# A change to a kernel

A Trainium2 kernel in Tile for eight cores. Each change is traced through the code before it is run; then its result is given, and at the end why.

## The inputs

From the reference program:

~~~python
D_MODEL = 1024
BATCH = 1
SEQ = 256
DEPTH = 2
CTX_LEN = 256
GRID_W = 64
HEAD_DIM = 64
ROPE_BASE = 10000.0
BLOCK = 128
A_HEADS = 8
A_KV = 2
WINDOW = 128
B_HEADS = 8
B_KV = 2
LRU_WIDTH = D_MODEL
LRU_BLOCKS = 16
LRU_BLOCK_DIM = LRU_WIDTH // LRU_BLOCKS
CONV_W = 4
LRU_C = 8.0
D_FF = 4 * D_MODEL
N_BRANCH = 3
ALPHA = (2 * DEPTH) ** 0.25
BETA = (8 * DEPTH) ** -0.25
LN_EPS = 1e-5
RMS_EPS = 1e-6
NEG_INF = -1e30
IN_COLS = (A_HEADS + 2 * A_KV + B_HEADS + 2 * B_KV) * HEAD_DIM + 2 * LRU_WIDTH + N_BRANCH * D_MODEL
kernel_name = "hybrid_parallel_gated_dit_block"
_drawn_inputs = setup_float32
def setup_float32(seed: int = 0) -> dict:
    key = jax.random.key(0)
    ks = jax.random.split(key, 32)
    f32 = jnp.float32
    L = DEPTH
    bd = LRU_BLOCK_DIM
    def nrm(k, shape, scale):
        return jax.random.normal(k, shape, f32) * scale
    u = jax.random.uniform(ks[17], (L, 2, LRU_WIDTH), f32, 0.9, 0.999)
    p = u ** (1.0 / LRU_C)
    c_lam = jnp.log(p) - jnp.log1p(-p)
    return {
        "x": nrm(ks[0], (BATCH, SEQ, D_MODEL), 1.0),
        "c": nrm(ks[1], (BATCH, D_MODEL), 1.0),
        "ctx": nrm(ks[2], (BATCH, CTX_LEN, D_MODEL), 1.0),
        "c_ctx": nrm(ks[3], (D_MODEL,), 1.0),
        "w_ada": nrm(ks[4], (L, D_MODEL, 6 * D_MODEL), D_MODEL ** -0.5),
        "b_ada": nrm(ks[5], (L, 6 * D_MODEL), 0.02),
        "w_in": nrm(ks[6], (L, D_MODEL, IN_COLS), D_MODEL ** -0.5),
        "a_sink": nrm(ks[7], (L, A_HEADS), 0.5),
        "b_q_gain": 1.0 + nrm(ks[8], (L, HEAD_DIM), 0.02),
        "b_k_gain": 1.0 + nrm(ks[9], (L, HEAD_DIM), 0.02),
        "c_conv_w": nrm(ks[10], (L, CONV_W, LRU_WIDTH), CONV_W ** -0.5),
        "c_conv_b": nrm(ks[11], (L, LRU_WIDTH), 0.02),
        "c_wr": nrm(ks[12], (L, 2, LRU_BLOCKS, bd, bd), bd ** -0.5),
        "c_br": nrm(ks[13], (L, 2, LRU_WIDTH), 0.02),
        "c_wi": nrm(ks[14], (L, 2, LRU_BLOCKS, bd, bd), bd ** -0.5),
        "c_bi": nrm(ks[15], (L, 2, LRU_WIDTH), 0.02),
        "c_lam": c_lam,
        "w_br_a": nrm(ks[18], (L, A_HEADS * HEAD_DIM, D_MODEL), BETA * (A_HEADS * HEAD_DIM) ** -0.5),
        "w_br_b": nrm(ks[19], (L, B_HEADS * HEAD_DIM, D_MODEL), BETA * (B_HEADS * HEAD_DIM) ** -0.5),
        "w_br_c": nrm(ks[20], (L, LRU_WIDTH, D_MODEL), BETA * LRU_WIDTH ** -0.5),
        "w_out": nrm(ks[21], (L, D_MODEL, D_MODEL), BETA * D_MODEL ** -0.5),
        "ln1_g": 1.0 + nrm(ks[22], (L, D_MODEL), 0.02),
        "ln1_b": nrm(ks[23], (L, D_MODEL), 0.02),
        "w_ff1": nrm(ks[24], (L, D_MODEL, D_FF), D_MODEL ** -0.5),
        "w_ff2": nrm(ks[25], (L, D_FF, D_MODEL), BETA * D_FF ** -0.5),
        "ln2_g": 1.0 + nrm(ks[26], (L, D_MODEL), 0.02),
        "ln2_b": nrm(ks[27], (L, D_MODEL), 0.02),
    }
def setup_float32(seed=0):
    import zlib
    import numpy as np
    out = dict(_drawn_inputs(seed))
    spreads = {}
    factors = {'a_sink': 179.496,
     'b_q_gain': 30.032,
     'b_k_gain': 29.766,
     'c_conv_b': 3.864,
     'c_br': 51.4,
     'c_bi': 25.645}
    for name, (base, spread) in spreads.items():
        noise = np.random.default_rng([zlib.crc32(name.encode()), seed]).standard_normal(out[name].shape)
        drawn = base * np.exp(spread * noise) if base else spread * noise
        out[name] = __import__('jax').numpy.asarray(drawn.astype(out[name].dtype))
    for name, factor in factors.items():
        out[name] = (out[name] * factor).astype(out[name].dtype)
    return out
def setup_inputs():
    return {k: jnp.asarray(v).astype(jnp.bfloat16) for k, v in setup_float32(0).items()}
~~~

## The kernel

This version passes the check below.

~~~python
import numpy as np
import ml_dtypes
import concourse.bass as bass
from concourse import mybir
BF = mybir.dt.bfloat16
F32 = mybir.dt.float32
ALU = mybir.AluOpType
AF = mybir.ActivationFunctionType
AX = mybir.AxisListType
ALPHA = 4.0 ** 0.25
LN_EPS = 1e-5
RMS_EPS = 1e-6
GROUPS = [list(range(8))]
def input_shard_spec():
    A = ("core_a", "core_b", "hbm")
    return {
        "c_conv_w": (None, None, A), "c_conv_b": (None, A),
        "c_br": (None, None, A), "c_bi": (None, None, A), "c_lam": (None, None, A),
        "c_wr": (None, None, A, None, None), "c_wi": (None, None, A, None, None),
        "w_br_a": (None, None, A), "w_br_b": (None, None, A), "w_br_c": (None, None, A),
        "w_out": (None, None, A), "w_ff1": (None, None, A), "w_ff2": (None, A, None),
        "ln1_g": (None, A), "ln1_b": (None, A), "ln2_g": (None, A), "ln2_b": (None, A),
        "a_sink": (None, A),
    }
def _consts():
    p = np.arange(128)
    d = p % 64
    inv = 10000.0 ** (-np.arange(16, dtype=np.float32) / 16)
    t = np.arange(256)
    pos = np.where((d < 32)[:, None], (t // 64)[None, :], (t % 64)[None, :]).astype(np.float32)
    ang = pos * inv[d % 16][:, None].astype(np.float32)
    perm = np.zeros((128, 128), np.float32)
    for m in range(128):
        if m % 32 < 16:
            perm[m + 16, m] = -1.0
        else:
            perm[m - 16, m] = 1.0
    ones = np.ones((128, 128), np.float32)
    ones[64:128, 0:64] = 0.0
    c32 = np.concatenate([np.cos(ang), np.sin(ang), perm, ones], 1).astype(np.float32)
    q = np.arange(128)[:, None]
    j = np.arange(128)[None, :]
    m0 = np.where(j > q, -1e30, 0.0)
    m1 = np.where(j < q, -1e30, 0.0)
    sel = np.zeros((128, 8))
    sel[:, [0, 2, 5, 7]] = 1
    s32 = np.zeros((128, 256))
    s32[0:32:2, 0:128] = -1.0 / 1024
    s32[1:32:2, 128:256] = -1.0 / 1024
    one = np.ones((128, 128))
    c16 = np.concatenate([np.eye(128), m0, m1, sel, one, s32], 1).astype(ml_dtypes.bfloat16)
    return c32, c16
def kernel(tc, ins, outs):
    nc = tc.nc
    V, S, G, T = nc.vector, nc.scalar, nc.gpsimd, nc.tensor
    out = outs[0]
    from contextlib import ExitStack
    es = ExitStack()
    with es:
        wp = es.enter_context(tc.sbuf_pool(name="wp", bufs=1))
        kp = es.enter_context(tc.sbuf_pool(name="kp", bufs=2))
        ps = es.enter_context(tc.psum_pool(name="ps", bufs=6))
        pt = es.enter_context(tc.psum_pool(name="pt", bufs=2))
        def W(shape, dt, name):
            return wp.tile(shape, dt, name=name)
        NOSYNC = mybir.DependencyInfo(mybir.DependencyClass.NoSync, mybir.DependencyReason.DATA)
        cur = {"load": None, "prev": [], "now": []}
        GELU, LNEXP = "gelu_apprx_tanh_and_others", "natural_log_exp_and_others"
        def phase(name):
            ld = S.preload_act_table_set(name)
            for i in cur["now"]:
                tc.add_manual_dep(ld.ins, i.ins.name, NOSYNC)
            if cur["load"] is not None:
                tc.add_manual_dep(ld.ins, cur["load"].ins.name, NOSYNC)
            cur["load"], cur["now"] = ld, []
        def act(*a, **kw):
            i = S.activation(*a, **kw)
            if cur["load"] is not None:
                tc.add_manual_dep(i.ins, cur["load"].ins.name, NOSYNC)
            cur["now"].append(i)
            return i
        rb = {}
        for nm in ("yab", "yc", "m", "r1"):
            for s in range(2):
                rb[nm, 0, s] = W([128, 8, 256], BF, f"rb_{nm}{s}")
            rb[nm, 1, 1] = rb[nm, 0, 0]
        for s in range(2):
            rb["ff", 0, s] = rb["yab", 0, s]
            rb["r2", 0, s] = rb["yc", 0, s]
        rb["yc", 1, 1] = rb["yab", 0, 1]
        rb["ff", 1, 1] = rb["m", 0, 1]
        rb["out", 1, 1] = rb["r1", 0, 1]
        for nm in ("s1", "s2"):
            for s in range(2):
                rb[nm, 0, s] = W([32, 256], BF, f"rb_{nm}{s}")
            rb[nm, 1, 1] = rb[nm, 0, 0]
        md1 = W([128, 8, 4], F32, "md1")
        md2 = {i: W([128, 8, 4], BF, f"md2{i}") for i in (0, 2)}
        shared = []
        for t in list(rb.values()) + [md1, md2[0], md2[2]]:
            if not any(t is u for u in shared):
                shared.append(t)
        cc = es.enter_context(tc.collective(replica_groups=GROUPS, shared_outs=[t[:] for t in shared], sems=32))
        semi = [0]
        def send(dst, src, pat, how="repeat"):
            sem = cc.sems[semi[0]]
            semi[0] += 1
            inc = cc.remote_dma_broadcast_einops(dst[:], src, remote_sem=sem, **{how: pat})
            trig = cc.last_trigger
            cc.wait_inc(sem, inc, acquire=[dst[:]])
            return trig
        SYNC = mybir.DependencyInfo(mybir.DependencyClass.Sync, mybir.DependencyReason.DATA)
        def after(trig, *loads):
            for ld in loads:
                tc.add_manual_dep(ld.ins, trig.ins.name, SYNC)
        AGP = "R p f -> S p R f"
        dma = nc.sync.dma_start
        adma = nc.scalar.dma_start
        pid = nc.sync.partition_id()
        kv = pid // 4
        own = bass.ds(pid * 128, 128)
        c32n, c16n = _consts()
        c32d = nc.inline_tensor(c32n, name="c32d")
        c16d = nc.inline_tensor(c16n, name="c16d")
        c16 = W([128, c16n.shape[1]], BF, "c16")
        c32 = W([128, c32n.shape[1]], F32, "c32")
        ident = c16[:, 0:128]
        masks = [c16[:, 128:256], c16[:, 256:384]]
        sel = [c16[:, 384:388], c16[:, 388:392]]
        ones16 = c16[:, 392:520]
        cosT, sinT, perm, ones = c32[:, 0:256], c32[:, 256:512], c32[:, 512:640], c32[:, 640:768]
        selmu, sele2 = c16[0:32, 520:648], c16[0:32, 648:776]
        onesb = ones[64:128, :]
        vr = W([64, 128], BF, "vr")
        crow = W([32, 128], BF, "crow")
        V.memset(vr[:], 1.0)
        V.memset(crow[:], 0.0)
        adma(out=crow[0:8, :], in_=ins["c_ctx"].rearrange("(k c) -> k c", c=128))
        adma(out=crow[8:16, :], in_=ins["c"].rearrange("o (k c) -> (o k) c", c=128))
        adma(out=c16[:], in_=c16d[:, :])
        wada = {}
        def alloc_ada(l):
            wada[l, False] = wp.tile([128, 8, 2, 128], BF, name="wadaA")
            wada[l, True] = wp.tile([128, 8, 4, 128], BF, name="wadaB")
        def load_ada(l, js):
            t = wada[l, js[0] > 1]
            v = ins["w_ada"][l].rearrange("(k p) (j c) -> p k j c", p=128, j=6)
            return [dma(out=t[:, :, j - 2 if j > 1 else j, :], in_=v[:, :, j, own]) for j in js]
        alloc_ada(0)
        load_ada(0, (1, 0))
        dma(out=crow[16:28, :], in_=ins["b_ada"].rearrange("l (j c) -> (l j) c", c=1024)[:, own])
        xn = wp.tile([128, 4, 1024], BF, name="xnw1")
        dma(out=xn[:, 0:2, :], in_=ins["ctx"][0].rearrange("(t p) c -> p t c", p=128))
        dma(out=xn[:, 2:4, :], in_=ins["x"][0].rearrange("(t p) c -> p t c", p=128))
        dma(out=vr[0:8, :], in_=ins["c_conv_w"].rearrange("l k c -> (l k) c"))
        dma(out=vr[8:10, :], in_=ins["c_conv_b"][:, :])
        dma(out=vr[10:14, :], in_=ins["c_br"].rearrange("l k c -> (l k) c"))
        dma(out=vr[14:18, :], in_=ins["c_bi"].rearrange("l k c -> (l k) c"))
        dma(out=vr[18:22, :], in_=ins["c_lam"].rearrange("l k c -> (l k) c"))
        win, wbrab, wbrc, wout, w1, w2 = [{} for _ in range(6)]
        def win_src(l):
            w = ins["w_in"][l]
            return (w[:, 1536:6656].rearrange("(k p) (t c) -> p k t c", p=128, t=5),
                    w[:, 0:1536].rearrange("(k p) (t c) -> p k t c", p=128, t=2))
        def load_wide(l, b):
            return dma(out=win[l][:, :, 384 + 128 * b:512 + 128 * b], in_=win_src(l)[0][:, :, b, own])
        def load_head(l, i):
            off = pid * 64 if i == 0 else kv * 64 + (512, 640)[i - 1]
            return [dma(out=win[l][:, :, 128 * i + 64 * b:128 * i + 64 * b + 64], in_=win_src(l)[1][:, :, b, bass.ds(off, 64)])
                    for b in range(2)]
        def load_br(l):
            wbrab[l] = W([128, 8, 128], BF, "wbrab")
            a = dma(out=wbrab[l][0:64], in_=ins["w_br_a"][l].rearrange("(h p) c -> p h c", p=64))
            b = dma(out=wbrab[l][64:128], in_=ins["w_br_b"][l].rearrange("(h p) c -> p h c", p=64))
            wbrc[l] = W([128, 8, 128], BF, "wbrc")
            c = dma(out=wbrc[l][:], in_=ins["w_br_c"][l].rearrange("(k p) c -> p k c", p=128))
            wout[l] = W([128, 8, 128], BF, "wout")
            d = dma(out=wout[l][:], in_=ins["w_out"][l].rearrange("(k p) c -> p k c", p=128))
            return [a, b, c, d]
        def load_w1(l):
            w1[l] = W([128, 8, 512], BF, "xnw1" if l else "w10")
            v = ins["w_ff1"][l].rearrange("(k p) c -> p k c", p=128)
            return [dma(out=w1[l][:, 4 * h:4 * h + 4], in_=v[:, 4 * h:4 * h + 4]) for h in range(2)]
        def load_w2(l):
            w2[l] = W([128, 4, 1024], BF, "hTw2" if l else "w20")
            v = ins["w_ff2"][l].rearrange("(k p) c -> p k c", p=128)
            return [dma(out=w2[l][:, 2 * h:2 * h + 2], in_=v[:, 2 * h:2 * h + 2]) for h in range(2)]
        bd = W([128, 4, 2, 128], BF, "bd")
        G.memset(bd[:], 0.0)
        vec = {i: W([128, 8, 4, 32], BF, f"vec{i}") for i in (0, 2)}
        vrow = W([128, 4, 2, 65], BF, "vrow")
        nmx = [W([128, 2, 128], BF, f"nmx{s}") for s in range(2)]
        xp = W([128, 2, 260], BF, "xp")
        for t in (nmx[0], nmx[1], xp, vec[0], vec[2]):
            G.memset(t[:], 0.0)
        G.memset(vrow[:], 1.0)
        win[0] = W([128, 8, 1024], BF, "win0")
        load_wide(0, 0)
        load_wide(0, 1)
        for i, n in enumerate(("ln1_g", "ln1_b", "ln2_g", "ln2_b")):
            dma(out=vr[22 + 2 * i:24 + 2 * i, :], in_=ins[n][:, :])
        dma(out=vr[58:60, 64:128], in_=ins["b_q_gain"][:, :])
        dma(out=vr[60:62, 64:128], in_=ins["b_k_gain"][:, :])
        snk = W([1, 2], BF, "snk")
        dma(out=snk[:], in_=ins["a_sink"].rearrange("l h -> h l"))
        def mmt():
            return ps.tile([128, 512], F32, name="mm")
        def tpt(shape, dt):
            return pt.tile(shape, dt, name="tp")
        phase(GELU)
        cps_ = tpt([128, 32], BF)
        T.transpose(cps_[:], crow[:], ident[0:32, 0:32])
        ct = W([128, 32], F32, "ct")
        V.tensor_copy(ct[:], cps_[:])
        cth = W([128, 16], F32, "cth")
        act(cth[:], ct[:, 0:16], AF.Tanh, scale=0.5)
        csl = W([128, 16], F32, "csl")
        V.scalar_tensor_tensor(out=csl[:], in0=cth[:], scalar=1.0, in1=ct[:, 0:16], op0=ALU.add, op1=ALU.mult)
        V.tensor_scalar(out=csl[:], in0=csl[:], scalar1=0.5, scalar2=None, op0=ALU.mult)
        chl = W([128, 8, 2, 2], BF, "chl")
        cv = csl[:].rearrange("p (v k) -> p k v", v=2)
        V.tensor_copy(chl[:, :, 0, :], cv)
        V.tensor_tensor(out=chl[:, :, 1, :], in0=cv, in1=chl[:, :, 0, :], op=ALU.subtract)
        mod = [W([128, 6, 2], F32, f"mod{l}") for l in range(2)]
        def ada(l, js):
            p = tpt([128, 24], F32)
            pv = p[:].rearrange("p (j h v) -> p j h v", j=6, h=2)
            for j in js:
                for k in range(8):
                    T.matmul(p[:, 4 * j:4 * j + 4], lhsT=wada[l, j > 1][:, k, j - 2 if j > 1 else j, :],
                             rhs=chl[:, k].rearrange("p h v -> p (h v)"), start=(k == 0), stop=(k == 7))
            j0, j1 = min(js), max(js) + 1
            mo = mod[l][:, j0:j1, :]
            V.tensor_tensor(out=mo, in0=pv[:, j0:j1, 0, :], in1=ct[:, 16 + 6 * l + j0:16 + 6 * l + j1].rearrange(
                "p (j o) -> p j o", o=1).broadcast_to([128, j1 - j0, 2]), op=ALU.add)
            V.tensor_tensor(out=mo, in0=mo, in1=pv[:, j0:j1, 1, :], op=ALU.add)
        ada(0, (1, 0))
        m1 = W([128, 4], F32, "m1")
        V.tensor_copy(m1[:, 0:2], mod[0][:, 0, :])
        V.tensor_scalar(out=m1[:, 2:4], in0=mod[0][:, 1, :], scalar1=1.0, scalar2=None, op0=ALU.add)
        t_md1 = send(md1, m1[:], AGP)
        ld = []
        for g, n in enumerate(("c_wr", "c_wi")):
            for b in range(2):
                ld.append(dma(out=bd[64 * b:64 * b + 64, :, g, 64 * b:64 * b + 64],
                              in_=ins[n][:, :, b].rearrange("l d i j -> i (l d) j")))
        ld += load_head(0, 0) + load_head(0, 1)
        ld.append(dma(out=c32[:], in_=c32d[:, :]))
        ld += load_head(0, 2)
        ld += load_ada(0, (3, 4, 2, 5))
        ld += [load_wide(0, b) for b in range(2, 5)]
        ld += load_w1(0)
        ld += load_br(0)
        xo = kp.tile([128, 4, 128], BF, name="xo", bufs=1)
        ld.append(dma(out=xo[:, 0:2, :], in_=ins["ctx"][0].rearrange("(t p) c -> p t c", p=128)[:, :, own]))
        ld.append(dma(out=xo[:, 2:4, :], in_=ins["x"][0].rearrange("(t p) c -> p t c", p=128)[:, :, own]))
        after(t_md1, *ld)
        hT = W([128, 8, 512], BF, "hTw2")
        for k in range(8):
            tp = tpt([128, 512], BF)
            for t in range(4):
                T.transpose(tp[:, 128 * t:128 * t + 128], xn[:, t, 128 * k:128 * k + 128], ident)
            if k % 2:
                V.tensor_copy(hT[:, k, :], tp[:])
            else:
                S.copy(hT[:, k, :], tp[:])
        for k in range(8):
            o = hT[:, k, 0:256]
            V.tensor_scalar(out=o, in0=o, scalar1=md1[:, k, 2:3], scalar2=md1[:, k, 0:1], op0=ALU.mult, op1=ALU.add)
            o = hT[:, k, 256:512]
            if k in (0, 2, 3, 5, 6):
                S.activation(o, o, AF.Identity, bias=md1[:, k, 1:2], scale=md1[:, k, 3:4])
            else:
                V.tensor_scalar(out=o, in0=o, scalar1=md1[:, k, 3:4], scalar2=md1[:, k, 1:2], op0=ALU.mult, op1=ALU.add)
        vps = tpt([128, 64], BF)
        T.transpose(vps[:], vr[:], ident[0:64, 0:64])
        vt = W([128, 64], F32, "vt")
        V.tensor_copy(vt[:], vps[:])
        hb = W([128, 8], F32, "hb")
        V.tensor_scalar(out=hb[:], in0=vt[:, 10:18], scalar1=0.5, scalar2=None, op0=ALU.mult)
        dg = W([128, 8, 128], BF, "dg")
        for i in range(8):
            G.tensor_scalar(out=dg[:, i, :], in0=ident, scalar1=vt[:, i:i + 1], scalar2=None, op0=ALU.mult)
        agb = W([128, 8], F32, "agb")
        V.tensor_scalar(out=agb[:], in0=vt[:, 22:30], scalar1=ALPHA, scalar2=None, op0=ALU.mult)
        hlm = W([4, 1], F32, "hlm")
        V.tensor_tensor(out=hlm[:], in0=c16[0:4, 2:3], in1=c16[0:4, 3:4], op=ALU.add)
        lnc = W([128, 2], F32, "lnc")
        V.memset(lnc[:, 0:1], float(np.log(0.5)))
        V.memset(lnc[:, 1:2], float(1.0 + 2.0 ** -23))
        rmsb = W([128, 1], F32, "rmsb")
        V.memset(rmsb[0:64, :], 1.0)
        V.memset(rmsb[64:128, :], RMS_EPS)
        sp = W([128, 4], F32, "sp")
        spt = W([128, 4], F32, "spt")
        lam = vt[:, 18:22]
        kcol = W([128, 4], F32, "kcol")
        sk = W([128, 2], F32, "sk")
        n8sk = W([128, 2], F32, "n8sk")
        snf = W([1, 2], F32, "snf")
        ax0 = kp.tile([128, 512], F32, name="ax", bufs=2)
        def late_vectors():
            S.activation(sp[:], lam, AF.Abs)
            act(sp[:], sp[:], AF.Exp, scale=-1.0)
            act(sp[:], sp[:], AF.Ln, bias=1.0)
            V.tensor_scalar(out=spt[:], in0=lam, scalar1=-1.0, scalar2=0.0, op0=ALU.mult, op1=ALU.max)
            V.tensor_tensor(out=sp[:], in0=sp[:], in1=spt[:], op=ALU.add)
            V.tensor_scalar(out=kcol[:], in0=sp[:], scalar1=-4.0, scalar2=None, op0=ALU.mult)
            V.tensor_copy(snf[:], snk[:])
            skp = tpt([128, 2], F32)
            T.matmul(skp[:], lhsT=ones[0:1, :], rhs=snf[:], start=True, stop=True)
            V.tensor_copy(sk[:], skp[:])
            V.tensor_scalar(out=n8sk[:], in0=sk[:], scalar1=-8.0, scalar2=None, op0=ALU.mult)
        def own_residual():
            tp = tpt([128, 512], BF)
            for t in range(4):
                T.transpose(tp[:, 128 * t:128 * t + 128], xo[:, t, :], ident)
            S.activation(ax0[:], tp[:], AF.Identity, scale=ALPHA)
        gs, bs = W([128, 3, 2], F32, "gs"), W([128, 3, 2], F32, "bs")
        g1h = W([128, 2, 2], F32, "g1h")
        gtmp = W([128, 3, 2], F32, "gtmp")
        def ln_set(i):
            ml, jsh, gcol = ((0, 3, 22), (1, 0, 26), (1, 3, 23))[i]
            G.tensor_scalar(out=gtmp[:, i, :], in0=mod[ml][:, jsh + 1, :], scalar1=1.0, scalar2=None, op0=ALU.add)
            G.tensor_scalar(out=gs[:, i, :], in0=gtmp[:, i, :], scalar1=vt[:, gcol:gcol + 1], scalar2=None, op0=ALU.mult)
            V.scalar_tensor_tensor(out=bs[:, i, :], in0=gtmp[:, i, :], scalar=vt[:, gcol + 2:gcol + 3],
                                   in1=mod[ml][:, jsh, :], op0=ALU.mult, op1=ALU.add)
            if i == 1:
                return None
            m2 = W([128, 4], BF, f"m2{i}")
            G.tensor_scalar(out=m2[:, 0:2], in0=gs[:, i, :], scalar1=-1.0, scalar2=None, op0=ALU.mult)
            G.tensor_copy(m2[:, 2:4], bs[:, i, :])
            t = send(md2[i], m2[:], AGP)
            for v in range(2):
                for h in range(2):
                    V.tensor_copy(vec[i][:, :, 2 * v + h, 0:1], md2[i][:, :, 2 * h + v:2 * h + v + 1])
            return t
        gsbs = {}
        def mk_gsbs(i, wt):
            t = gsbs[i] = W([128, 512], BF, f"gsbs{i}")
            p = mmt()
            for k in range(8):
                T.matmul(p[:], lhsT=vec[i][:, k].rearrange("p a b -> p (a b)"), rhs=wt[:, k, :], start=(k == 0), stop=(k == 7))
            S.copy(t[:], p[:])
        def ln_send(l, nm, s, r, gi):
            tr_ = None
            r16 = kp.tile([128, 256], BF, name="h", bufs=8)
            V.tensor_copy(r16[:], r)
            rq = kp.tile([128, 256], BF, name="h", bufs=8)
            S.activation(rq[:], r, AF.Square)
            sp_ = tpt([4, 256], F32)
            T.matmul(sp_[:], lhsT=sel[0], rhs=r16[:], start=True, stop=False)
            T.matmul(sp_[:], lhsT=sel[1], rhs=rq[:], start=False, stop=True)
            st = kp.tile([4, 2, 256], BF, name="st", bufs=2)
            V.tensor_copy(st[:, 0, :], sp_[:])
            V.scalar_tensor_tensor(out=st[:, 1, :], in0=st[:, 0, :], scalar=hlm[:, 0:1], in1=sp_[:], op0=ALU.mult, op1=ALU.subtract)
            ts_ = send(rb["s" + nm, l, s], st[:, 1, :], "R p f -> S (R p) f")
            if gi is not None:
                rt = kp.tile([128, 256], BF, name="h", bufs=8)
                V.tensor_scalar(out=rt[:], in0=r, scalar1=gs[:, gi, s:s + 1], scalar2=None, op0=ALU.mult)
                tr_ = send(rb["r" + nm, l, s], rt[:], AGP)
            return tr_, ts_
        def ln_recv(l, nm, s, corr_wanted):
            st = rb["s" + nm, l, s]
            p = mmt()
            T.matmul(p[:, 0:256], lhsT=selmu, rhs=st[:], start=True, stop=True)
            T.matmul(p[:, 256:512], lhsT=sele2, rhs=st[:], start=True, stop=True)
            mu, e2 = p[:, 0:256], p[:, 256:512]
            b = 64 * s
            corr = None
            var = kp.tile([128, 256], F32, name="var")
            S.activation(var[:], mu, AF.Square)
            if corr_wanted:
                corr = kp.tile([128, 256], BF, name="corr")
                S.copy(corr[b:b + 32, :], mu[b:b + 32, :])
            V.scalar_tensor_tensor(out=var[:], in0=var[:], scalar=-1.0, in1=e2, op0=ALU.mult, op1=ALU.add)
            V.tensor_scalar(out=var[:], in0=var[:], scalar1=0.0, scalar2=LN_EPS, op0=ALU.max, op1=ALU.add)
            act(var[:], var[:], AF.Ln)
            if corr_wanted:
                act(corr[b + 32:b + 64, :], var[b + 32:b + 64, :], AF.Exp, scale=0.5)
            rstd = kp.tile([128, 256], F32, name="rstd")
            act(rstd[:], var[:], AF.Exp, scale=-0.5)
            return dict(mu=mu, rstd=rstd, corr=corr)
        def ln_norm(r, st):
            t = kp.tile([128, 256], F32, name="f1", bufs=6)
            V.tensor_tensor(out=t[:], in0=r, in1=st["mu"], op=ALU.subtract)
            V.tensor_tensor(out=t[:], in0=t[:], in1=st["rstd"][:], op=ALU.mult)
            return t
        def affine(dst, t, g, b):
            V.tensor_scalar(out=dst, in0=t[:], scalar1=g, scalar2=b, op0=ALU.mult, op1=ALU.add)
        pend = []
        def layer(l, src, ax):
            streams = (1,) if l else (0, 1)
            lo0 = 256 if l else 0
            def proj(c0, ss):
                if l == 0:
                    p = mmt()
                    for k in range(8):
                        T.matmul(p[:], lhsT=win[l][:, k, c0:c0 + 128], rhs=hT[:, k, :], start=(k == 0), stop=(k == 7))
                    return [(p[:], 0, 512)]
                res = []
                for s in ss:
                    p = mmt()
                    for k in range(8):
                        T.matmul(p[:, 0:256], lhsT=win[l][:, k, c0:c0 + 128], rhs=src(k, s), start=(k == 0), stop=(k == 7))
                    res.append((p[:, 0:256], 256 * s, 256 * s + 256))
                return res
            zq = kp.tile([128, 512], F32, name="zq", bufs=1)
            zk = kp.tile([128, 512], F32, name="zk", bufs=1)
            def do_xr(ss):
                for p, lo, hi in proj(384, ss):
                    for s in range(lo // 256, hi // 256):
                        V.tensor_copy(xp[:, s, 1:257], p[:, 256 * s - lo:256 * s - lo + 256])
            def do_z(z, c0, ss, gcol):
                pieces = proj(c0, ss)
                for p, lo, hi in pieces:
                    V.tensor_scalar(out=z[:, lo:hi], in0=p, scalar1=gcol, scalar2=None, op0=ALU.mult)
                return pieces
            def do_v(ss):
                for s in ss:
                    for t in (2 * s, 2 * s + 1):
                        p = tpt([128, 128], F32)
                        for k in range(8):
                            lh = src(k, s)[:, 128 * (t % 2):128 * (t % 2) + 128]
                            T.matmul(p[:], lhsT=lh, rhs=win[l][:, k, 256:384], start=(k == 0), stop=(k == 7))
                        V.tensor_copy(vrow[:, t, :, 0:64], p[:].rearrange("p (h d) -> p h d", h=2))
            if l:
                phase(GELU)
                do_xr((0,))
                do_xr((1,))
            else:
                do_xr((0, 1))
            gl = kp.tile([128, 512], F32, name="gl", bufs=1)
            yrp = proj(512, (1,))
            cps = mmt()
            for s in range(2):
                for j in range(4):
                    T.matmul(cps[:, 256 * s:256 * s + 256], lhsT=dg[:, 4 * l + j, :], rhs=xp[:, s, j:j + 256],
                             start=(j == 0), stop=(j == 3))
            xc = kp.tile([128, 512], BF, name="xc", bufs=1)
            V.tensor_scalar(out=xc[:], in0=cps[:], scalar1=vt[:, 8 + l:9 + l], scalar2=None, op0=ALU.add)
            for p, lo, hi in yrp:
                act(gl[:, lo:hi], p, AF.Gelu_apprx_tanh)
            tr, ti = [], []
            for d in range(2):
                for g, lst in ((0, tr), (1, ti)):
                    p = mmt()
                    T.matmul(p[:], lhsT=bd[:, 2 * l + d, g, :], rhs=xc[:], start=True, stop=True)
                    t = kp.tile([128, 512], F32, name=f"t{g}{d}", bufs=1)
                    act(t[:], p[:], AF.Tanh, bias=hb[:, 4 * g + 2 * l + d:4 * g + 2 * l + d + 1], scale=0.5)
                    lst.append(t)
            def rms(pieces, c0):
                sq = kp.tile([128, 512], F32, name="f2", bufs=3)
                for p, lo, hi in pieces:
                    S.activation(sq[64:128, lo:hi], p[64:128, :], AF.Square)
                p = mmt()
                T.matmul(p[:, c0:512], lhsT=onesb, rhs=sq[64:128, c0:512], start=True, stop=True)
                rs = kp.tile([128, 512], F32, name="f2", bufs=3)
                act(rs[:, c0:512], p[:, c0:512], AF.Ln, bias=rmsb[:], scale=1.0 / 64)
                act(rs[:, c0:512], rs[:, c0:512], AF.Exp, scale=-0.5)
                return rs
            def rope(z):
                p2 = mmt()
                T.matmul(p2[:, 0:256], lhsT=perm, rhs=z[:, 256:512], start=True, stop=True)
                t1 = kp.tile([128, 256], F32, name="f1", bufs=6)
                V.tensor_tensor(out=t1[:], in0=p2[:, 0:256], in1=sinT, op=ALU.mult)
                G.tensor_tensor(out=z[:, 256:512], in0=z[:, 256:512], in1=cosT, op=ALU.mult)
                V.tensor_tensor(out=z[:, 256:512], in0=t1[:], in1=z[:, 256:512], op=ALU.add)
            def scaled(z, rs, c0, name):
                o = kp.tile([128, 512], BF, name=name, bufs=1)
                V.tensor_tensor(out=o[:, c0:512], in0=z[:, c0:512], in1=rs[:, c0:512], op=ALU.mult)
                return o
            gt = kp.tile([128, 3, 512], BF, name="gt", bufs=1)
            def gate(j):
                for p, lo, hi in proj(640 + 128 * j, (1,)):
                    S.copy(gt[:, j, lo:hi], p)
            qg, kg = vt[:, 58 + l:59 + l], vt[:, 60 + l:61 + l]
            phase(LNEXP)
            if l == 0:
                rq_ = rms(do_z(zq, 0, (0, 1), qg), 0)
                rope(zq)
                rk_ = rms(do_z(zk, 128, (0, 1), kg), 0)
                rope(zk)
                do_v((0, 1))
                late_vectors()
            else:
                rk_ = rms(do_z(zk, 128, (0, 1), kg), 0)
                rope(zk)
                rq_ = rms(do_z(zq, 0, (1,), qg), 256)
                rope(zq)
                do_v((0,))
                do_v((1,))
            qT = scaled(zq, rq_, lo0, "qT")
            kT = scaled(zk, rk_, 0, "kT")
            if l == 0:
                ada(0, (3, 4, 2, 5))
                G.tensor_scalar(out=g1h[:, 0, :], in0=mod[0][:, 2, :], scalar1=0.5, scalar2=None, op0=ALU.mult)
                t_md2 = ln_set(0)
                alloc_ada(1)
                load_ada(1, (1, 0))
                load_ada(1, (2, 3, 4, 5))
            gate(0)
            if l:
                gate(1)
                gate(2)
                mk_gsbs(2, w1[1])
            HS = (slice(0, 64), slice(64, 128))
            def att_max(s):
                nk = 256 * (s + 1)
                q0 = 256 * s
                mx = kp.tile([128, 2, 2], F32, name="mx", bufs=4)
                for qt in range(2):
                    for h in range(2):
                        p = mmt()
                        msk = h == 0 and s == 1
                        T.matmul(p[:, 0:nk], lhsT=qT[HS[h], q0 + 128 * qt:q0 + 128 * qt + 128], rhs=kT[HS[h], 0:nk],
                                 start=True, stop=not msk)
                        if msk:
                            c = 256 + 128 * (1 - qt)
                            T.matmul(p[:, c:c + 128], lhsT=ident, rhs=masks[qt], start=False, stop=True)
                        V.reduce_max(out=mx[:, h, qt:qt + 1], in_=p[:, 0:nk], axis=AX.X)
                nm = nmx[s]
                V.tensor_scalar(out=nm[:, :, 0:1], in0=mx[:, 0, :].rearrange("p (a b) -> p a b", b=1), scalar1=-1.0,
                                scalar2=n8sk[:, l:l + 1], op0=ALU.mult, op1=ALU.min)
                V.tensor_scalar(out=nm[:, :, 64:65], in0=mx[:, 1, :].rearrange("p (a b) -> p a b", b=1), scalar1=-1.0,
                                scalar2=None, op0=ALU.mult)
                tp = tpt([128, 256], BF)
                for qt in range(2):
                    T.transpose(tp[:, 128 * qt:128 * qt + 128], nm[:, qt, :], ident)
                nmT = kp.tile([128, 256], BF, name="h", bufs=8)
                V.tensor_copy(nmT[:], tp[:])
                es = kp.tile([128, 2], F32, name="es", bufs=4)
                act(es[:], nm[:, :, 0:1].rearrange("p a b -> p (a b)"), AF.Exp, bias=sk[:, l:l + 1], scale=0.125)
                return nmT, es
            def att_prob(s, nmT):
                q = slice(256 * s, 256 * s + 256)
                pT = [kp.tile([128, 2 * (s + 1), 256], BF, name=f"pT{s}{h}", bufs=1) for h in range(2)]
                for c2 in range(s + 1):
                    for h in range(2):
                        p = mmt()
                        for e in range(2):
                            c = 2 * c2 + e
                            o = p[:, 256 * e:256 * e + 256]
                            msk = h == 0 and c2 == 1
                            T.matmul(o, lhsT=kT[HS[h], 128 * c:128 * c + 128], rhs=qT[HS[h], q], start=True, stop=False)
                            T.matmul(o, lhsT=ones16[HS[h], :], rhs=nmT[HS[h], :], start=False, stop=not msk)
                            if msk:
                                qt = 1 - e
                                T.matmul(o[:, 128 * qt:128 * qt + 128], lhsT=ident, rhs=masks[1 - qt], start=False, stop=True)
                        act(pT[h][:, 2 * c2:2 * c2 + 2, :].rearrange("p a b -> p (a b)"), p[:], AF.Exp, scale=0.125)
                return pT
            def att_out(s, pT, es):
                nch = 2 * (s + 1)
                yps = ps.tile([128, 2, 2, 65], F32, name="mm")
                for h in range(2):
                    for qt in range(2):
                        for c in range(nch):
                            T.matmul(yps[:, qt, h, :], lhsT=pT[h][:, c, 128 * qt:128 * qt + 128], rhs=vrow[:, c, h, :],
                                     start=(c == 0), stop=(c == nch - 1))
                dn = kp.tile([128, 2, 2], F32, name="dn", bufs=4)
                V.tensor_tensor(out=dn[:, :, 0:1], in0=yps[:, :, 0, 64:65], in1=es[:].rearrange("p (a b) -> p a b", b=1), op=ALU.add)
                V.tensor_copy(dn[:, :, 1:2], yps[:, :, 1, 64:65])
                V.reciprocal(dn[:], dn[:])
                y = kp.tile([128, 2, 2, 64], BF, name="h", bufs=8)
                V.tensor_tensor(out=y[:], in0=yps[:, :, :, 0:64], in1=dn[:].rearrange("p a (b o) -> p a b o", o=1).broadcast_to([128, 2, 2, 64]), op=ALU.mult)
                tp = tpt([128, 256], BF)
                for qt in range(2):
                    T.transpose(tp[:, 128 * qt:128 * qt + 128], y[:, qt].rearrange("p h d -> p (h d)"), ident)
                yT = kp.tile([128, 256], BF, name="h", bufs=8)
                S.copy(yT[:], tp[:])
                return send(rb["yab", l, s], yT[:], AGP)
            mxs = {s: att_max(s) for s in streams}
            trig = {}
            if l == 0:
                gate(1)
                trig["yab", 0] = att_out(0, att_prob(0, mxs[0][0]), mxs[0][1])
                gate(2)
                mk_gsbs(0, w1[0])
            pl = att_prob(1, mxs[1][0])
            hsum = []
            for d in range(2):
                a, u = tr[d], ti[d]
                kc = kcol[:, 2 * l + d:2 * l + d + 1]
                act(a[:], a[:], AF.Exp, bias=kc, scale=kc)
                if l == 0:
                    G.tensor_tensor(out=u[:], in0=u[:], in1=xc[:], op=ALU.mult)
                    G.tensor_tensor(out=u[:], in0=u[:], in1=xc[:], op=ALU.add)
                else:
                    V.scalar_tensor_tensor(out=u[:], in0=u[:], scalar=1.0, in1=xc[:], op0=ALU.add, op1=ALU.mult)
                q = kp.tile([128, 512], F32, name="f2", bufs=3)
                S.activation(q[:], a[:], AF.Square)
                act(q[:], q[:], AF.Ln, bias=lnc[:, 1:2], scale=-1.0)
                act(q[:], q[:], AF.Exp, scale=0.5, bias=lnc[:, 0:1])
                V.tensor_tensor(out=u[:], in0=u[:], in1=q[:], op=ALU.mult)
                h = kp.tile([128, 512], F32, name=("zq", "zk")[d], bufs=1)
                if d == 0:
                    V.tensor_tensor_scan(out=h[:], data0=a[:], data1=u[:], initial=0.0, op0=ALU.mult, op1=ALU.add)
                else:
                    V.tensor_tensor_scan(out=h[:, 0:256][:, ::-1], data0=a[:, 0:256][:, ::-1], data1=u[:, 0:256][:, ::-1],
                                         initial=0.0, op0=ALU.mult, op1=ALU.add)
                    V.tensor_tensor_scan(out=h[:, 256:512][:, ::-1], data0=a[:, 256:512][:, ::-1], data1=u[:, 256:512][:, ::-1],
                                         initial=h[:, 0:1], op0=ALU.mult, op1=ALU.add)
                hsum.append(h)
            yc = kp.tile([128, 512], BF, name="yc", bufs=1)
            V.tensor_tensor(out=hsum[0][:, lo0:512], in0=hsum[0][:, lo0:512], in1=hsum[1][:, lo0:512], op=ALU.add)
            V.tensor_tensor(out=yc[:, lo0:512], in0=hsum[0][:, lo0:512], in1=gl[:, lo0:512], op=ALU.mult)
            for s in streams:
                trig["yc", s] = send(rb["yc", l, s], yc[:, 256 * s:256 * s + 256], AGP)
            trig["yab", 1] = att_out(1, pl, mxs[1][1])
            phase(GELU)
            for s in streams:
                g3 = gt[:, :, 256 * s:256 * s + 256]
                act(g3, g3, AF.Tanh, scale=0.5)
            phase(LNEXP)
            if l == 0:
                own_residual()
                after(trig["yab", 1], *load_w2(0))
            r = kp.tile([128, 512], F32, name="r", bufs=1)
            for s in streams:
                sl = slice(256 * s, 256 * s + 256)
                ya, yc_ = rb["yab", l, s], rb["yc", l, s]
                pa, pb, pc = mmt(), mmt(), mmt()
                for k in range(8):
                    T.matmul(pc[:, 0:256], lhsT=wbrc[l][:, k, :], rhs=yc_[:, k, :], start=(k == 0), stop=(k == 7))
                for k in range(8):
                    T.matmul(pa[:, 0:256], lhsT=wbrab[l][0:64, k, :], rhs=ya[0:64, k, :], start=(k == 0), stop=(k == 7))
                    T.matmul(pb[:, 0:256], lhsT=wbrab[l][64:128, k, :], rhs=ya[64:128, k, :], start=(k == 0), stop=(k == 7))
                m = kp.tile([128, 256], BF, name="h", bufs=8)
                ta = [kp.tile([128, 256], F32, name="f1", bufs=6) for _ in range(3)]
                for j, p in enumerate((pa, pb, pc)):
                    V.scalar_tensor_tensor(out=ta[j][:], in0=gt[:, j, sl], scalar=1.0, in1=p[:, 0:256], op0=ALU.add, op1=ALU.mult)
                V.tensor_tensor(out=ta[0][:], in0=ta[0][:], in1=ta[1][:], op=ALU.add)
                V.tensor_tensor(out=m[:], in0=ta[0][:], in1=ta[2][:], op=ALU.add)
                trig["m", s] = send(rb["m", l, s], m[:], AGP)
            for s in streams:
                sl = slice(256 * s, 256 * s + 256)
                po = mmt()
                for k in range(8):
                    T.matmul(po[:, 0:256], lhsT=wout[l][:, k, :], rhs=rb["m", l, s][:, k, :], start=(k == 0), stop=(k == 7))
                V.scalar_tensor_tensor(out=r[:, sl], in0=po[:, 0:256], scalar=g1h[:, l, s:s + 1], in1=ax[:, sl],
                                       op0=ALU.mult, op1=ALU.add)
                trig["r1", s], trig["s1", s] = ln_send(l, "1", s, r[:, sl], 2 * l)
            if l == 0:
                win[1] = W([128, 8, 1024], BF, "win1")
                after(trig["s1", 1], load_wide(1, 0), load_wide(1, 1), *load_head(1, 1), *load_head(1, 0), *load_head(1, 2),
                      load_wide(1, 2), load_wide(1, 3))
            ap = W([128, 16, 512], BF, "win0")
            aT, part = ap[:, 0:4, :], ap[:, 4:12, :]
            ax1 = kp.tile([128, 512], F32, name="ax", bufs=2)
            rs2 = {}
            nax = kp.tile([128, 512], F32, name="ax", bufs=2) if l == 0 else None
            rr = kp.tile([128, 512], F32, name="r", bufs=1)
            def mlp1(s):
                sl = slice(256 * s, 256 * s + 256)
                st = ln_recv(l, "1", s, True)
                for f in range(4):
                    p = mmt()
                    fs = slice(128 * f, 128 * f + 128)
                    for k in range(8):
                        T.matmul(p[:, 0:256], lhsT=w1[l][:, k, fs], rhs=rb["r1", l, s][:, k, :], start=(k == 0), stop=False)
                    T.matmul(p[:, 0:256], lhsT=gsbs[2 * l][64 * s:64 * s + 64, fs], rhs=st["corr"][64 * s:64 * s + 64, :],
                             start=False, stop=True)
                    u = kp.tile([128, 256], F32, name="f1", bufs=6)
                    S.activation(u[:], p[:, 0:256], AF.Relu)
                    V.tensor_tensor(out=aT[:, f, sl], in0=u[:], in1=u[:], op=ALU.mult)
                q2 = rs2[s] = kp.tile([128, 256], F32, name="rs2")
                S.activation(q2[:], st["rstd"][:], AF.Square)
                affine(ax1[:, sl], ln_norm(r[:, sl], st), agb[:, l:l + 1], agb[:, 2 + l:3 + l])
            def mlp2(s):
                sl = slice(256 * s, 256 * s + 256)
                for m_ in range(8):
                    p = mmt()
                    for f in range(4):
                        T.matmul(p[:, 0:256], lhsT=w2[l][:, f, 128 * m_:128 * m_ + 128], rhs=aT[:, f, sl], start=(f == 0), stop=(f == 3))
                    if m_ % 2:
                        V.tensor_copy(part[:, m_, sl], p[:, 0:256])
                    else:
                        S.copy(part[:, m_, sl], p[:, 0:256])
                trig["ff", s] = send(rb["ff", l, s], part[:, :, sl], "R p S f -> S p R f", how="rearrange")
            def post(s):
                sl = slice(256 * s, 256 * s + 256)
                p = mmt()
                for k in range(8):
                    T.matmul(p[:, 0:256], lhsT=ident, rhs=rb["ff", l, s][:, k, :], start=(k == 0), stop=(k == 7))
                t = kp.tile([128, 256], F32, name="f1", bufs=6)
                V.tensor_tensor(out=t[:], in0=p[:, 0:256], in1=rs2[s][:], op=ALU.mult)
                V.scalar_tensor_tensor(out=rr[:, sl], in0=t[:], scalar=mod[l][:, 5, s:s + 1], in1=ax1[:, sl], op0=ALU.mult, op1=ALU.add)
                ln_send(l, "2", s, rr[:, sl], None)
            def norm2(s):
                sl = slice(256 * s, 256 * s + 256)
                st = ln_recv(l, "2", s, False)
                t = ln_norm(rr[:, sl], st)
                if l == 0:
                    h = kp.tile([128, 256], BF, name="h", bufs=8)
                    affine(h[:], t, gs[:, 1, s:s + 1], bs[:, 1, s:s + 1])
                    trig["r2", s] = send(rb["r2", 0, s], h[:], AGP)
                    affine(nax[:, sl], t, agb[:, 4:5], agb[:, 6:7])
                else:
                    xo_ = kp.tile([128, 256], BF, name="h", bufs=8)
                    affine(xo_[:], t, vt[:, 26 + l:27 + l], vt[:, 28 + l:29 + l])
                    tp = tpt([128, 256], BF)
                    for t in range(2):
                        T.transpose(tp[:, 128 * t:128 * t + 128], xo_[:, 128 * t:128 * t + 128], ident)
                    xr_ = kp.tile([128, 256], BF, name="h", bufs=8)
                    V.tensor_copy(xr_[:], tp[:])
                    send(outv, xr_[:].rearrange("p (t c) -> p t c", t=2), "R p t c -> S p t R c")
            if l == 0:
                mlp1(0)
                ada(1, (1, 0))
                ada(1, (2, 3, 4, 5))
                G.tensor_scalar(out=g1h[:, 1, :], in0=mod[1][:, 2, :], scalar1=0.5, scalar2=None, op0=ALU.mult)
                ln_set(1)
                mlp2(0)
                mlp1(1)
                post(0)
                mlp2(1)
                norm2(0)
                post(1)
                norm2(1)
                after(trig["ff", 0], load_wide(1, 4), *load_w1(1), *load_w2(1))
                after(trig["r2", 1], *load_br(1))
                ln_set(2)
            else:
                mlp1(1)
                mlp2(1)
                post(1)
                norm2(1)
            return nax
        outv = rb["out", 1, 1][:].rearrange("p a b -> p (a b)").rearrange("p (t r c) -> p t r c", t=2, r=8)
        nax = layer(0, lambda k, s: hT[:, k, 256 * s:256 * s + 256], ax0)
        layer(1, lambda k, s: rb["r2", 0, s][:, k, :], nax)
        dma(out=out[0].rearrange("(t p) c -> p t c", p=128), in_=rb["out", 1, 1][:].rearrange("p a b -> p (a b)").rearrange("p (t f) -> p t f", t=2))
~~~

## The check

Each version is built for the chip and then run in the instruction-level simulator with its race detector on. The run must end, and the outputs must be finite and agree with the reference within bounds. A version can fail by a data race, a semaphore race, a deadlock, NaN or inf, wrong values, a read of memory that it has not written, or a refusal by the build. The simulator fills memory that was never written with NaN and refuses most reads of bytes that still belong to an earlier tile. Tile gives a tile its slot at its first write; tiles of one tag take their slots in the order in which the code first writes them, while other ready work may be reordered; a deadlock over slots is found when the kernel is built.

## Change 1, to the kernel above

~~~diff
--- before.py
+++ after.py
@@ -196,7 +196,6 @@
         G.memset(vrow[:], 1.0)
         win[0] = W([128, 8, 1024], BF, "win0")
         load_wide(0, 0)
-        load_wide(0, 1)
         for i, n in enumerate(("ln1_g", "ln1_b", "ln2_g", "ln2_b")):
             dma(out=vr[22 + 2 * i:24 + 2 * i, :], in_=ins[n][:, :])
         dma(out=vr[58:60, 64:128], in_=ins["b_q_gain"][:, :])
@@ -237,9 +236,9 @@
         ada(0, (1, 0))
         m1 = W([128, 4], F32, "m1")
         V.tensor_copy(m1[:, 0:2], mod[0][:, 0, :])
-        V.tensor_scalar(out=m1[:, 2:4], in0=mod[0][:, 1, :], scalar1=1.0, scalar2=None, op0=ALU.add)
+        i_m1 = V.tensor_scalar(out=m1[:, 2:4], in0=mod[0][:, 1, :], scalar1=1.0, scalar2=None, op0=ALU.add)
         t_md1 = send(md1, m1[:], AGP)
-        ld = []
+        ld = [load_wide(0, 1)]
         for g, n in enumerate(("c_wr", "c_wi")):
             for b in range(2):
                 ld.append(dma(out=bd[64 * b:64 * b + 64, :, g, 64 * b:64 * b + 64],
@@ -254,7 +253,8 @@
         xo = kp.tile([128, 4, 128], BF, name="xo", bufs=1)
         ld.append(dma(out=xo[:, 0:2, :], in_=ins["ctx"][0].rearrange("(t p) c -> p t c", p=128)[:, :, own]))
         ld.append(dma(out=xo[:, 2:4, :], in_=ins["x"][0].rearrange("(t p) c -> p t c", p=128)[:, :, own]))
-        after(t_md1, *ld)
+        ld += load_w2(0)
+        after(i_m1, *ld)
         hT = W([128, 8, 512], BF, "hTw2")
         for k in range(8):
             tp = tpt([128, 512], BF)
@@ -320,24 +320,24 @@
         g1h = W([128, 2, 2], F32, "g1h")
         gtmp = W([128, 3, 2], F32, "gtmp")
         def ln_set(i):
+            E = V if i == 1 else G
             ml, jsh, gcol = ((0, 3, 22), (1, 0, 26), (1, 3, 23))[i]
-            G.tensor_scalar(out=gtmp[:, i, :], in0=mod[ml][:, jsh + 1, :], scalar1=1.0, scalar2=None, op0=ALU.add)
-            G.tensor_scalar(out=gs[:, i, :], in0=gtmp[:, i, :], scalar1=vt[:, gcol:gcol + 1], scalar2=None, op0=ALU.mult)
+            E.tensor_scalar(out=gtmp[:, i, :], in0=mod[ml][:, jsh + 1, :], scalar1=1.0, scalar2=None, op0=ALU.add)
+            E.tensor_scalar(out=gs[:, i, :], in0=gtmp[:, i, :], scalar1=vt[:, gcol:gcol + 1], scalar2=None, op0=ALU.mult)
             V.scalar_tensor_tensor(out=bs[:, i, :], in0=gtmp[:, i, :], scalar=vt[:, gcol + 2:gcol + 3],
                                    in1=mod[ml][:, jsh, :], op0=ALU.mult, op1=ALU.add)
             if i == 1:
                 return None
             m2 = W([128, 4], BF, f"m2{i}")
-            G.tensor_scalar(out=m2[:, 0:2], in0=gs[:, i, :], scalar1=-1.0, scalar2=None, op0=ALU.mult)
-            G.tensor_copy(m2[:, 2:4], bs[:, i, :])
-            t = send(md2[i], m2[:], AGP)
-            for v in range(2):
-                for h in range(2):
-                    V.tensor_copy(vec[i][:, :, 2 * v + h, 0:1], md2[i][:, :, 2 * h + v:2 * h + v + 1])
-            return t
+            E.tensor_scalar(out=m2[:, 0:2], in0=gs[:, i, :], scalar1=-1.0, scalar2=None, op0=ALU.mult)
+            E.tensor_copy(m2[:, 2:4], bs[:, i, :])
+            return send(md2[i], m2[:], AGP)
         gsbs = {}
         def mk_gsbs(i, wt):
             t = gsbs[i] = W([128, 512], BF, f"gsbs{i}")
+            for v in range(2):
+                for h in range(2):
+                    G.tensor_copy(vec[i][:, :, 2 * v + h, 0:1], md2[i][:, :, 2 * h + v:2 * h + v + 1])
             p = mmt()
             for k in range(8):
                 T.matmul(p[:], lhsT=vec[i][:, k].rearrange("p a b -> p (a b)"), rhs=wt[:, k, :], start=(k == 0), stop=(k == 7))
@@ -498,7 +498,7 @@
                 t_md2 = ln_set(0)
                 alloc_ada(1)
                 load_ada(1, (1, 0))
-                load_ada(1, (2, 3, 4, 5))
+                load_ada(1, (3, 4))
             gate(0)
             if l:
                 gate(1)
@@ -575,7 +575,6 @@
                 gate(1)
                 trig["yab", 0] = att_out(0, att_prob(0, mxs[0][0]), mxs[0][1])
                 gate(2)
-                mk_gsbs(0, w1[0])
             pl = att_prob(1, mxs[1][0])
             hsum = []
             for d in range(2):
@@ -614,7 +613,10 @@
             phase(LNEXP)
             if l == 0:
                 own_residual()
-                after(trig["yab", 1], *load_w2(0))
+                ada(1, (1, 0))
+                ada(1, (3, 4))
+                ln_set(1)
+                ln_set(2)
             r = kp.tile([128, 512], F32, name="r", bufs=1)
             for s in streams:
                 sl = slice(256 * s, 256 * s + 256)
@@ -632,6 +634,8 @@
                 V.tensor_tensor(out=ta[0][:], in0=ta[0][:], in1=ta[1][:], op=ALU.add)
                 V.tensor_tensor(out=m[:], in0=ta[0][:], in1=ta[2][:], op=ALU.add)
                 trig["m", s] = send(rb["m", l, s], m[:], AGP)
+            if l == 0:
+                mk_gsbs(0, w1[0])
             for s in streams:
                 sl = slice(256 * s, 256 * s + 256)
                 po = mmt()
@@ -706,20 +710,18 @@
                     send(outv, xr_[:].rearrange("p (t c) -> p t c", t=2), "R p t c -> S p t R c")
             if l == 0:
                 mlp1(0)
-                ada(1, (1, 0))
-                ada(1, (2, 3, 4, 5))
-                G.tensor_scalar(out=g1h[:, 1, :], in0=mod[1][:, 2, :], scalar1=0.5, scalar2=None, op0=ALU.mult)
-                ln_set(1)
                 mlp2(0)
                 mlp1(1)
                 post(0)
                 mlp2(1)
                 norm2(0)
                 post(1)
+                ada(1, (2,))
+                ada(1, (5,))
+                G.tensor_scalar(out=g1h[:, 1, :], in0=mod[1][:, 2, :], scalar1=0.5, scalar2=None, op0=ALU.mult)
                 norm2(1)
-                after(trig["ff", 0], load_wide(1, 4), *load_w1(1), *load_w2(1))
-                after(trig["r2", 1], *load_br(1))
-                ln_set(2)
+                after(trig["ff", 0], load_wide(1, 4), *load_ada(1, (2, 5)), *load_w1(1))
+                after(trig["r2", 1], *load_br(1), *load_w2(1))
             else:
                 mlp1(1)
                 mlp2(1)
~~~

### Trace

1. Hunks in order.
 - `load_wide(0, 1)` leaves the early `win0` loads and becomes the first entry of `ld`.
 - The second `m1` write gets the name `i_m1`.
 - `load_w2(0)` (tag `w20`) joins `ld`, and the list now hangs on `i_m1` instead of `t_md1`.
 - `ln_set` picks V for i == 1 and G otherwise; its `vec` copies move to `mk_gsbs`, on G.
 - The layer 0 prefetch of `wada[1, True]` (tag `wadaB`) shrinks from j = 2, 3, 4, 5 to j = 3, 4.
 - `mk_gsbs(0, w1[0])` moves from after `gate(2)` to after the `m` sends.
 - `ada(1, (1, 0))`, `ada(1, (3, 4))`, `ln_set(1)` and `ln_set(2)` move up to `own_residual()`.
 - `ada(1, (2,))`, `ada(1, (5,))` and the `g1h[:, 1, :]` write go after `post(1)`.
 - `load_ada(1, (2, 5))` joins the `after(trig["ff", 0], ...)` line behind `norm2(1)`; `load_w2(1)` moves to the `r2` line.

2. Can the new head of `ld` form a cycle? `i_m1` needs `mod[0][:, 1, :]`, hence `ada(0, (1, 0))`, hence `chl`, `ct`, `crow` and `wada[0, False]`. Those loads are coded before `ld`: `load_ada(0, (1, 0))`, the `b_ada` row and the `adma` rows. None is in `ld`, so the Sync edge points forward only. `load_wide(0, 1)` fills columns 512 to 639 of `win[0]`; the first reader is `proj(512, (1,))`, coded later in `layer`. That closes.

3. Does `load_w2(0)` still precede its reader under the same name? `w2[0]` is assigned in `ld`, and `mlp2(0)` reads `w2[l][:, f, ...]` much later. The old call is removed, so tag `w20` has one tile. It takes no slot from `hTw2`, whose tiles are `hT` and then `w2[1]`.

4. Are the operands of `ln_set` and `mk_gsbs` legal on their engines? `gtmp`, `gs`, `mod`, `vt`, `m2`, `vec` and `md2` are all SBUF tiles. The Trainium skill's PSUM page bars GpSimd from PSUM only, and no operand here is PSUM. `vec[0]` is zeroed by `G.memset`, then column 0 of each 32-wide group is copied from `md2[0]`, then the matmul reads it. `md2[0]` is received by `send` in `ln_set(0)`, coded earlier. For i = 2, `md2[2]` is sent by `ln_set(2)` in layer 0, and `mk_gsbs(2, w1[1])` runs in layer 1 after `load_w1(1)`. `gsbs[0]` is created before `mlp1(0)` reads it.

5. Do the early modulation calls have their inputs? `ada(1, (1, 0))` reads `wada[1, False]`, whose two columns `load_ada(1, (1, 0))` wrote. `ada(1, (3, 4))` reads `wada[1, True][:, k, j - 2, :]`, that is columns 1 and 2, which `load_ada(1, (3, 4))` wrote. `ln_set(1)` reads `mod[1]` rows 0 and 1; `ln_set(2)` reads rows 3 and 4. All are written first.

6. Who writes columns 0 and 3 of `wada[1, True]` before `ada(1, (2,))` and `ada(1, (5,))`? The layer 0 tail in code order is: `post(1)`, `ada(1, (2,))`, `ada(1, (5,))`, the `g1h` write, `norm2(1)`, and then the `after(...)` line. `load_ada(1, (2, 5))` is an argument of that last line, so its two DMAs are created when the line runs, after both `ada` calls have been traced.

7. The bytes. The tile is `[128, 8, 4, 128]` in BF, so a partition holds 8192 bytes, with 1024 per k and 256 per column. For j = 2 the index is `j - 2` = 0: k = 0 reads bytes 0 to 255, k = 3 reads 3072 to 3327, k = 7 reads 7168 to 7423. For j = 5 the column is 3: k = 0 reads 768 to 1023, k = 7 reads 7936 to 8191. The writes present so far cover only columns 1 and 2: 256 to 767 for k = 0 and 7424 to 7935 for k = 7. The overlap is empty in every k.

8. Might an earlier write stand in? `alloc_ada(1)` makes a new tile under name `wadaB` in a pool with `bufs=1`. It takes the slot at its first write, the j = 3 load, after the layer 0 tile is released by `ada(0, (3, 4, 2, 5))`. The layer 0 load had filled all four columns, so bytes 0 to 255 and 768 to 1023 still carry layer 0's j = 2 and j = 5 weights. Those belong to the earlier tile, and the simulator refuses that read.

9. Could a schedule put the load first? Tile derives dependencies from the order of accesses in the code, so a read coded before a write is ordered as write-after-read: the later DMA waits for the matmuls. The `after` edge to `trig["ff", 0]` only adds a wait on the load. No line makes `ada` wait for it, so the read comes first on every schedule.

10. Is anything else failing earlier? Semaphores: 3 sends of `md1` and `md2`; layer 0 has 2 each of yab, yc, m, s1, r1, ff, s2 and r2, which is 16; layer 1 has 8. The total is 27, below `sems=32`, and each send takes its own semaphore in an order common to all cores. `ada` with one j writes `mod[1][:, 2:3, :]` or `[:, 5:6, :]` with matching `ct` columns 24 and 27, so shapes agree. `load_w2(1)` and `load_br(1)` wait on `trig["r2", 1]`, recorded by `norm2(1)` above. The `tp` tiles of the added `ada` calls are read at once by V and released. None of these fails.

11. Weighing: the read of columns 0 and 3 is certain, lies on the path to `g1h[:, 1, :]` and `mod[1][:, 5]`, and comes before anything else suspect. Were it not refused, layer 1 would use layer 0's gate weights and give wrong values; the refusal comes sooner. The forecast is a refused read of bytes still belonging to the earlier `wadaB` tile.

Verdict before the run: it reads memory that it has not written, or goes out of bounds (chance of passing: 3 in 100).

### Result

The version read memory that it had not written, or went out of bounds.

~~~text
concourse.bass_interp.WorkerFailure: Worker process crashed during simulation: 1 (exit code 1), 2 (exit code 1), 3 (exit code 1), 4 (exit code 1), 6 (exit code 1), 7 (exit code 1), 8 (exit code 1)
Worker 1 raised RuntimeError: Attempt to read data for sbuf tensor wadaB_546 (id: 88) accessed memory that's potentially conflicting with
- wadaB_136 (line 144, id: 26)
(The other workers' errors are in this exception's `raised`, and on stderr.)
~~~

## Trying a fix

Step 6 found it, and step 8 its form: `wadaB_546` (id 88) is the layer 1 tile whose columns 0 and 3 are read unwritten, and `wadaB_136` (line 144, id 26) is the layer 0 tile. `load_ada(1, (2, 5))` must be coded before `ada(1, (2,))`.

~~~diff
--- before.py
+++ after.py
@@ -717,9 +717,10 @@
                 norm2(0)
                 post(1)
+                after(trig["ff", 0], *load_ada(1, (2, 5)))
                 ada(1, (2,))
                 ada(1, (5,))
                 G.tensor_scalar(out=g1h[:, 1, :], in0=mod[1][:, 2, :], scalar1=0.5, scalar2=None, op0=ALU.mult)
                 norm2(1)
-                after(trig["ff", 0], load_wide(1, 4), *load_ada(1, (2, 5)), *load_w1(1))
+                after(trig["ff", 0], load_wide(1, 4), *load_w1(1))
                 after(trig["r2", 1], *load_br(1), *load_w2(1))
             else:
~~~

Both loads now precede their readers, so the matmuls wait for columns 0 and 3. `trig["ff", 0]` is recorded by `mlp2(0)` above, so the edge points forward. No tile, tag or semaphore is added; the count stays 27 of 32. The late `ada` calls now wait on that send, whose inputs do not need them. What remains is a fault hidden behind the refusal, perhaps in the moved `ln_set(2)` or `mk_gsbs(0, w1[0])`; their inputs are all coded earlier. Chance of passing: 88 in 100.

The patched version passed the check.

The run confirms that coding the two loads before `ada(1, (2,))` suffices, and that neither `ln_set(2)` nor `mk_gsbs(0, w1[0])` hid a second fault that the check finds; the patched version was not run on a chip. The patch cures the fault and keeps the deferral behind `trig["ff", 0]`. Restoring `load_ada(1, (2, 3, 4, 5))` at the early prefetch would also supply the columns, but takes back that part of the change. That alternative was not run.

## Why change 1 failed

The deciding rule comes from the code and Tile's dependency tracking: a read coded before a write is ordered ahead of it, and the manual edge delays only the load. Before the change, `load_ada(1, (2, 3, 4, 5))` in the early prefetch filled all four columns ahead of every reader.

A chip would be harmed too, by the code (not run): the matmuls would take layer 0's j = 2 and j = 5 weights into `g1h[:, 1, :]` and `mod[1][:, 5, :]`, finite but wrong.

The trace in hindsight. Steps 6 to 8 decided it: the code order, the byte ranges and the slot's previous owner. Step 10's counts hold: 3 sends of `md1` and `md2`, 16 in layer 0 and 8 in layer 1 (yab, yc, m, s1, r1, ff, s2 and the output) make 27. Its `ct` columns hold too: 16 + 6 + 2 = 24 and 16 + 6 + 5 = 27. Step 9's order agrees with the refusal and with the pass of the patched version, where only the place of these loads differs.

To carry over. When a weight load is split and part of it deferred, check that each deferred column's load is coded before its reader: otherwise the reader gets bytes that its tile has not written, and in a one-slot tag that an earlier tile filled they still belong to that tile.
